# A change to a kernel

A Trainium2 kernel in raw Bass. Each change is traced through the code before it is run; then its result is given, and at the end why.

## The inputs

From the reference program:

~~~python
D_MODEL = 1024
BATCH = 1
SEQ = 512
DEPTH = 2
HEAD_DIM = 64
N_HEADS_DIL = 6
N_HEADS_DSA = 4
N_HEADS_MLA = 6
MIX_WIDTH = (N_HEADS_DIL + N_HEADS_DSA + N_HEADS_MLA) * HEAD_DIM
DILATIONS = ((128, 1), (512, 4), (2048, 16))
IDX_HEADS = 8
IDX_DIM = 64
DSA_TOPK = 256
Q_BLOCK = 128
MLA_Q_RANK = 256
MLA_KV_RANK = 128
MLA_NOPE = 64
MLA_ROPE = 32
MLA_V = 64
ROPE_THETA = 10000.0
N_BUCKETS = 32
MAX_DISTANCE = 2048
N_BIAS_HEADS = N_HEADS_DIL + N_HEADS_DSA
N_EXPERTS = 64
TOP_K = 8
EXPERT_FF = 256
SHARED_FF = 256
ROUTED_SCALE = 2.5
MOE_BLOCK = 128
DN_ALPHA = (2 * DEPTH) ** 0.25
DN_BETA = (8 * DEPTH) ** -0.25
LN_EPS = 1e-5
RMS_EPS = 1e-6
IN_SIZES = (
    N_HEADS_DIL * HEAD_DIM, N_HEADS_DIL * HEAD_DIM, N_HEADS_DIL * HEAD_DIM,
    N_HEADS_DSA * HEAD_DIM, N_HEADS_DSA * HEAD_DIM, N_HEADS_DSA * HEAD_DIM,
    IDX_HEADS * IDX_DIM, IDX_DIM, IDX_HEADS,
    MLA_Q_RANK, MLA_KV_RANK, MLA_ROPE,
)
VALUE_SEGMENTS = (2, 5)
IN_WIDTH = sum(IN_SIZES)
~~~

The reference program's inputs, by name, type and shape:

~~~text
x: float32 [1, 512, 1024]
positions: int32 [1, 512]
w_in: float32 [2, 1024, 2920]
mla_q_norm: float32 [2, 256]
mla_w_uq: float32 [2, 256, 576]
mla_kv_norm: float32 [2, 128]
mla_w_ukv: float32 [2, 128, 768]
w_out: float32 [2, 1024, 1024]
ln1_g: float32 [2, 1024]
ln1_b: float32 [2, 1024]
router_w: float32 [2, 1024, 64]
router_bias: float32 [2, 64]
exp_w1: float32 [2, 64, 1024, 256]
exp_w3: float32 [2, 64, 1024, 256]
exp_w2: float32 [2, 64, 256, 1024]
sh_w1: float32 [2, 1024, 256]
sh_w3: float32 [2, 1024, 256]
sh_w2: float32 [2, 256, 1024]
ln2_g: float32 [2, 1024]
ln2_b: float32 [2, 1024]
rel_bias: float32 [32, 10]
~~~

## The kernel

This version passes the check below. Parts that the changes do not touch are left out, as marked.

~~~python
import math
from contextlib import ExitStack
import numpy as np
import concourse.bass as bass
import concourse.mybir as mybir
from concourse.alu_op_type import AluOpType as ALU
F32 = mybir.dt.float32
I32 = mybir.dt.int32
F32R = mybir.dt.float32r
BF16 = mybir.dt.bfloat16
ACT = mybir.ActivationFunctionType
AX = mybir.AxisListType
P = 128
D, SEQ, DEPTH = 1024, 512, 2
NT = SEQ // P
KD = D // P
HD = 64
H_DIL, H_DSA, H_MLA = 6, 4, 6
DILATIONS = ((128, 1), (512, 4), (2048, 16))
H_IDX = 8
# ... lines 21 to 28 left out
SCALE = HD ** -0.5
# ... lines 30 to 32 left out
CAP = P
# ... lines 34 to 47 left out
CHUNKS = ((C_IW, REST_WIDTH // 2), (C_IW + REST_WIDTH // 2, REST_WIDTH // 2), (C_IK, HD), (C_IQ, 256), (C_IQ + 256, 256),
          (0, 256), (256, 256), (512, 256), (C_DV, 192), (C_DV + 192, 192),
          (C_SQ, 256), (C_SK, 256), (C_SV, 256))
CHUNK_MAX = 256
# ... lines 52 to 54 left out
PEN_AT = {1: 0, 2: 2 * P, 3: 5 * P}
# ... lines 56 to 89 left out
def _places():
    j, held = np.arange(CAP), np.zeros(CAP)
# ... lines 92 to 94 left out
    held[b6 * 64 + b5 * 32 + b4 * 16 + b3 * 8 + b2 * 4 + b1 * 2 + b0] = j
    return held
def _named(ctx, nc, names):
    return {n: ctx.enter_context(nc.semaphore(n)) for n in names.split()}
def _two_views(nc, ctx, name, shape):
    at = -(-nc.sbuf_base // 32) * 32
    loaded = ctx.enter_context(nc.sbuf_tensor(name, shape, F32))
    return loaded, nc.alloc_sbuf_tensor_at(name + "_lo", shape, F32R, offset=at)
# ... lines 103 to 108 left out
def _load_first_chunk(sp, d, sb, l, landed):
    w = d["w_in"][bass.ds(l, 1)].rearrange("o (p k) c -> p (o k) c", k=KD)
    c0, n = CHUNKS[0]
    sp.dma_start(sb["w_chunk"][:], w[:, :, c0:c0 + n]).then_inc(landed, 16)
def _setup(nc, d, sb):
    with ExitStack() as ctx:
        S = _named(ctx, nc, "consts_in x_in table_in positions_in bias_psum bias_row bias_row_out flip0_in flip1_in flip2_in flip3_in flip4_in mask_in bias_turned bias_out bias_stored "
# ... lines 116 to 128 left out
        ps = ctx.enter_context(nc.psum_tensor("ps_bias", [P, 2, 512], F32))
# ... lines 130 to 132 left out
        with nc.Block() as block:
# ... lines 134 to 164 left out
            def _(pe):
                pe.wait_ge(S["table_in"], 48)
                for c in range(2):
                    pe.matmul(ps[0:10, c, 0:half], raw[:], onehot[:, c * half:(c + 1) * half],
# ... lines 169 to 178 left out
            def _(dve):
                dve.wait_ge(S["table_in"], 48)
                for c in range(2):
                    dve.wait_ge(S["bias_psum"], c + 1)
                    dve.scalar_tensor_tensor(out=brow[:, c * half:(c + 1) * half], in0=ps[0:10, c, 0:half],
# ... lines 184 to 198 left out
                    i.then_inc(S["angle"], 1)
                    steps += 1
                    dve.wait_ge(S["angle"], steps)
                dve.wait_ge(S["angle"], steps)
                done(dve.tensor_scalar(turns[:], sines, 1.0 / (2 * math.pi), None, ALU.mult))
                done(dve.tensor_copy(turns_i[:], turns[:]))
                done(dve.tensor_copy(turns[:], turns_i[:]))
                c1 = 6.28125
                c2 = float(np.float32(round((2 * math.pi - c1) * 2 ** 21) / 2 ** 21))
                c3 = 2 * math.pi - c1 - c2
                for part in (c1, c2, c3):
                    done(dve.scalar_tensor_tensor(out=sines, in0=turns[:], scalar=-part, in1=sines,
                                                  op0=ALU.mult, op1=ALU.add))
                done(dve.tensor_scalar(ang[:, :, 0, :], sines, math.pi / 2, None, ALU.add))
                done(dve.tensor_scalar(turns[:], ang[:, :, 0, :], math.pi, -2 * math.pi, ALU.is_gt, ALU.mult))
                done(dve.tensor_tensor(ang[:, :, 0, :], ang[:, :, 0, :], turns[:], ALU.add))
                lim = 3.1415925
                dve.tensor_scalar(ang[:], ang[:], lim, -lim, ALU.min, ALU.max).then_inc(S["quarter"], 1)
            @block.scalar
            def _(act):
                act.wait_ge(S["quarter"], 1)
                act.activation(sb["rope"][:], ang[:], ACT.Sin).then_inc(S["sines"], 1)
                for h in range(10):
                    act.wait_ge(S["bias_turned"], h + 1)
                    act.copy(bias[:, h, :], ps_f[h % 4][:]).then_inc(S["bias_out"], 1)
        _restart(nc, S)
def _units():
    u = [("xT", k) for k in range(KD)]
# ... lines 227 to 236 stand in the diff
    return u
BANKS1 = 8
LOWER_AT = {(3, 8): 7, (2, 0): 8, (2, 10): 9, (1, 6): 10}
def _projections(nc, d, sb, l):
    units = _units()
    place = {x: i for i, x in enumerate(units)}
    chunk_of = {"rest": lambda x: x[1], "ik": lambda x: IK_CHUNK, "iq": lambda x: 3 + x[1] // 2,
                "dqk": lambda x: 5 + x[1] // 2, "dv": lambda x: 8 + x[1], "sqk": lambda x: 10 + x[1] // 2,
                "sv": lambda x: 12}
    last_use = {chunk_of[x[0]](x): u for u, x in enumerate(units) if x[0] in chunk_of}
# ... lines 247 to 253 stand in the diff
        w_lo = ctx.enter_context(nc.sbuf_tensor("w_lo", [P, 2, KD, CHUNK_MAX], F32R))
        xT_hi = ctx.enter_context(nc.sbuf_tensor("xT_hi", [P, KD, SEQ], F32R))
        xT_lo = ctx.enter_context(nc.sbuf_tensor("xT_lo", [P, KD, SEQ], F32R))
        w_uq = ctx.enter_context(nc.sbuf_tensor("w_uq", [P, 2, H_MLA * MQ], F32))
# ... lines 258 to 269 stand in the diff
        score = ctx.enter_context(nc.sbuf_tensor("score", [P, PEN_COLUMNS], F32))
        top8 = ctx.enter_context(nc.sbuf_tensor("top8", [P, 8], F32))
        ms = ctx.enter_context(nc.sbuf_tensor("ms", [P, 2, NT], F32))
        ps = [ctx.enter_context(nc.psum_tensor(f"pp{i}", [P, 512], F32)) for i in range(BANKS1)]
        x_sb = sb["x"]
        junk = score
        ident = sb["ident"][:]
        iw = lambda i, g: rest[:, i, g:g + 1]
        cq = rest[:, :, C_CQ - REST0:C_CKV - REST0]
        ckv = rest[:, :, C_CKV - REST0:C_KR - REST0]
        kraw = rest[:, :, C_KR - REST0:IN_WIDTH - REST0]
        cos, sin = sb["rope"][:, :, 0, :], sb["rope"][:, :, 1, :]
        with nc.Block() as block:
            @block.sync
            def _(sp):
                w = d["w_in"][bass.ds(l, 1)].rearrange("o (p k) c -> p (o k) c", k=KD)
                def chunk(c):
                    if c >= 2:
                        sp.wait_ge(S["w_lo"], c)
                    c0, n = CHUNKS[c]
                    sp.dma_start(wbuf[:, :, 0:n], w[:, :, c0:c0 + n]).then_inc(S["w_in"], 16)
                chunk(1)
                sp.dma_start(g_q[:], d["mla_q_norm"][bass.ds(l, 1)].rearrange("o (j p) -> p (o j)", p=P), allow_slow_non_contiguous=True).then_inc(S["small_in"], 16)
                sp.dma_start(g_kv[:], d["mla_kv_norm"][bass.ds(l, 1)].rearrange("o (j p) -> p (o j)", p=P), allow_slow_non_contiguous=True).then_inc(S["small_in"], 16)
                sp.dma_start(w_uq[:], d["mla_w_uq"][bass.ds(l, 1)].rearrange("o (j p) c -> p (o j) c", p=P)).then_inc(S["small_in"], 16)
                sp.dma_start(w_ukv[:].rearrange("p h a c -> p (h a c)"),
                             d["mla_w_ukv"][bass.ds(l, 1)].rearrange("o p c -> p (o c)")).then_inc(S["small_in"], 16)
                for c in range(2, len(CHUNKS)):
                    if c == len(CHUNKS) - 1:
                        sp.wait_ge(sb["out_stored"], (l + 1) * (16 * NT))
                    chunk(c)
            @block.tensor
            def _(pe):
                waited = set()
                for u, x in enumerate(units):
                    kind = x[0]
# ... lines 306 to 311 stand in the diff
                        pe.wait_ge(S["w_lo"], c + 1)
                        wc_hi, wc_lo = w_hi[:, c % 2], w_lo[:, c % 2]
                    if kind == "xT":
                        for t in range(NT):
                            mm = pe.transpose(out[:, t * P:(t + 1) * P], x_sb[:, t, x[1]::KD], ident)
                    elif kind in ("rest", "dv", "sv"):
                        t = x[-1]
                        n = CHUNKS[c][1]
                        rows = slice(t * P, (t + 1) * P)
                        for k in range(KD):
                            if x == ("rest", 0, 0):
                                pe.wait_ge(S["unit_out"], k + 1)
                                pe.wait_ge(S["xT_lo"], k + 1)
                            pe.matmul(out[:, 0:n], xT_hi[:, k, rows], wc_hi[:, k, 0:n], start=(k == 0), stop=False)
                            pe.matmul(out[:, 0:n], xT_hi[:, k, rows], wc_lo[:, k, 0:n], start=False, stop=False)
                            mm = pe.matmul(out[:, 0:n], xT_lo[:, k, rows], wc_hi[:, k, 0:n],
                                           start=False, stop=(k == KD - 1))
                    elif kind in ("ik", "iq", "dqk", "sqk"):
                        m = x[1] % 2 if kind != "ik" else 0
                        cols = slice(m * P, (m + 1) * P)
                        for k in range(KD):
                            pe.matmul(out[:, :], wc_hi[:, k, cols], xT_hi[:, k, :], start=(k == 0), stop=False)
                            pe.matmul(out[:, :], wc_hi[:, k, cols], xT_lo[:, k, :], start=False, stop=False)
                            mm = pe.matmul(out[:, :], wc_lo[:, k, cols], xT_hi[:, k, :],
                                           start=False, stop=(k == KD - 1))
                    elif kind in ("cqT", "ckvT"):
                        if x == ("cqT", 0):
                            pe.wait_ge(S["latent_ready"], 2 * NT)
                        for t in range(NT):
                            src = cq[:, t, x[1] * P:(x[1] + 1) * P] if kind == "cqT" else ckv[:, t, :]
# ... lines 342 to 352 stand in the diff
                            pe.wait_ge(S["unit_out"], place[("ckvT",)] + 1)
                            pe.wait_ge(S["small_in"], 64)
                        n = H_MLA * MQ // 2
                        for j in range(2):
                            mm = pe.matmul(out[:, 0:n], cqT[:, j, t * P:(t + 1) * P],
                                           w_uq[:, j, c2 * n:(c2 + 1) * n], start=(j == 0), stop=(j == 1))
                    elif kind == "kn":
                        mm = pe.matmul(out[0:HD, :], w_ukv[:, x[1], 0, :], ckvT[:, :], start=True, stop=True)
                    elif kind == "mv":
                        mm = pe.matmul(out[:, 0:H_MLA * HD].rearrange("p (h c) -> p h c", c=HD),
                                       ckvT[:, x[1] * P:(x[1] + 1) * P], w_ukv[:, :, 1, :],
                                       start=True, stop=True)
                    elif kind == "qT":
                        if x[1] == 0:
                            pe.wait_ge(S["q_roped"], 2)
                        for t in range(NT):
                            mm = pe.transpose(out[0:MQ, t * P:(t + 1) * P], q_tm[:, t, x[1], :], ident)
                    elif kind == "krT":
                        pe.wait_ge(S["k_roped"], 2)
                        pe.wait_ge(S["kr_zero"], 1)
                        for t in range(NT):
                            mm = pe.transpose(out[0:MQ, t * P:(t + 1) * P], kr[:, t, :], ident)
                    mm.then_inc(S["unit_made"], 1)
            def halves(c):
                n = CHUNKS[c][1]
                if c == IK_CHUNK:
                    twice = lambda w: w[:, c % 2, :, 0:2 * n].rearrange("p k (a c) -> p k a c", a=2)
                    return wbuf[:, :, 0:n].unsqueeze(2).to_broadcast([P, KD, 2, n]), twice(w_hi), twice(w_lo)
                raw = wbuf if c else sb["w_chunk"]
                return raw[:, :, 0:n], w_hi[:, c % 2, :, 0:n], w_lo[:, c % 2, :, 0:n]
            @block.scalar
            def _(act):
                def upper(c):
                    if c:
                        act.wait_ge(S["w_in"], 16 * c)
                    if c >= 2:
                        act.wait_ge(S["unit_made"], last_use[c - 2] + 1)
                    raw, hi, lo = halves(c)
                    act.copy(hi, raw).then_inc(S["w_hi"], 1)
                upper(0)
                for u, x in enumerate(units):
                    kind = x[0]
                    src = ps[u % BANKS1]
                    act.wait_ge(S["unit_made"], u + 1)
                    if kind == "xT":
                        o = act.copy(xT_hi[:, x[1], :], src[:, :])
                    elif kind == "rest":
# ... lines 400 to 408 stand in the diff
                        o = act.activation(cqT[:, x[1], :], src[:, :], ACT.Copy, scale=g_q[:, x[1]:x[1] + 1])
# ... lines 410 to 416 stand in the diff
                        o = act.activation(rel[:, n % 2, 0:w], src[:, 0:w], ACT.Relu)
                    elif kind == "mq":
                        hh = H_MLA // 2
                        o = act.copy(q_tm[:, x[1], x[2] * hh:(x[2] + 1) * hh, :].rearrange("p h c -> p (h c)"),
                                     src[:, 0:hh * MQ])
                    elif kind == "kn":
                        o = act.copy(sb["mkT"][0:HD, x[1], :], src[0:HD, :])
                    elif kind == "mv":
                        o = act.copy(sb["mv"][:, x[1], :], src[:, 0:H_MLA * HD])
                    elif kind == "qT":
                        o = act.copy(sb["mqT"][0:MQ, x[1], :], src[0:MQ, :])
                    elif kind == "krT":
                        o = act.copy(sb["mkT"][HD:MQ, :, :],
                                     src[HD:MQ, :].unsqueeze(1).to_broadcast([ROPE, H_MLA, SEQ]))
                    elif kind == "dqk":
                        o = act.copy(sb["dqkT"][:, x[1], :], src[:, :])
                    elif kind == "dv":
                        o = act.copy(sb["dv"][:, x[2], x[1] * 192:x[1] * 192 + 192], src[:, 0:192])
                    elif kind == "sqk":
                        o = act.copy(sb["sqkT"][:, x[1], :], src[:, :])
                    elif kind == "sv":
                        o = act.copy(sb["sv"][:, x[1], :], src[:, 0:256])
                    o.then_inc(S["unit_out"], 1)
                    if u in split_after:
                        upper(split_after[u])
                    if x == ("rest", 1, NT - 1):
                        act.wait_ge(S["unit_out"], u + 1)
                        for t in range(NT):
                            if t:
# ... lines 446 to 452 left out
                        act.activation(ms[:], ms[:], ACT.Sqrt).then_inc(S["root"], 1)
            @block.vector
            def _(dve):
                steps = 0
                def step(i):
                    nonlocal steps
                    i.then_inc(S["dve_step"], 1)
                    steps += 1
                    dve.wait_ge(S["dve_step"], steps)
                def lower(c):
                    dve.wait_ge(S["w_hi"], c + 1)
                    raw, hi, lo = halves(c)
                    dve.tensor_tensor(lo, raw, hi.bitcast(F32), ALU.subtract).then_inc(S["w_lo"], 1)
                dve.memset(kr[:, :, 0:HD], 0.0).then_inc(S["kr_zero"], 1)
                lower(0)
                for k in range(KD):
                    dve.wait_ge(S["unit_out"], k + 1)
                    dve.tensor_tensor(xT_lo[:, k, :], ps[k][:], xT_hi[:, k, :].bitcast(F32), ALU.subtract
                                      ).then_inc(S["xT_lo"], 1)
                for c in range(1, 4):
                    lower(c)
                dve.wait_ge(S["squares"], 2 * NT)
                for j, n in enumerate((RQ, RKV)):
                    dve.tensor_scalar(ms[:, j, :], ms[:, j, :], 1.0 / n, RMS_EPS, ALU.mult, ALU.add
                                      ).then_inc(S["mean_squares"], 1)
                dve.wait_ge(S["root"], 1)
                step(dve.reciprocal(ms[:], ms[:]))
                for t in range(NT):
                    dve.tensor_scalar(cq[:, t, :], cq[:, t, :], ms[:, 0, t:t + 1], None, ALU.mult
# ... lines 482 to 489 stand in the diff
                    sc = score[:, PEN_AT[i]:PEN_AT[i] + w]
                    for g in range(H_IDX):
                        dve.wait_ge(S["unit_out"], place[("idx", i, g)] + 1)
                        if g == 0:
                            o = dve.tensor_scalar(sc, rel[:, n % 2, 0:w], iw(i, g), None, ALU.mult)
                        else:
                            dve.wait_ge(S["rel_used"], n)
                            o = dve.scalar_tensor_tensor(out=sc, in0=rel[:, n % 2, 0:w], scalar=iw(i, g),
                                                         in1=sc, op0=ALU.mult, op1=ALU.add)
                        o.then_inc(S["rel_used"], 1)
                        n += 1
                    dve.wait_ge(S["rel_used"], n)
                    diag = score[:, PEN_AT[i] + w - P:PEN_AT[i] + w]
                    step(dve.tensor_tensor(diag, diag, sb["mask"][:, SEQ - P:SEQ], ALU.add))
                for i in (3, 2, 1):
                    w = P * (i + 1)
                    sc = score[:, PEN_AT[i]:PEN_AT[i] + w]
                    for q in range(TOPK_KEYS // 8):
                        if (i, q) in LOWER_AT:
                            lower(LOWER_AT[i, q])
                        step(dve.max(top8[:], sc))
                        step(dve.match_replace(sc, top8[:], sc, TAKEN))
                    dve.tensor_scalar(sb["pen"][:, PEN_AT[i]:PEN_AT[i] + w], sc, TAKEN / 2, NEG, ALU.is_gt, ALU.mult)
                for c in range(11, len(CHUNKS)):
                    lower(c)
            @block.gpsimd
            def _(pool):
                steps = 0
# ... lines 518 to 523 left out
                def rope(lo, hi, out_lo, out_hi, c, s, r, done):
# ... lines 525 to 528 left out
                    pool.tensor_tensor(out_lo, out_lo, r[1], ALU.subtract).then_inc(done, 1)
# ... lines 530 to 533 left out
                pool.wait_ge(S["unit_out"], place[("rest", 1, NT - 1)] + 1)
                rope(kraw[:, :, 0:half], kraw[:, :, half:ROPE], kr[:, :, HD:HD + half], kr[:, :, HD + half:MQ],
                     cos, sin, [rot[:, j, :, 0, :] for j in range(2)], S["k_roped"])
                pool.wait_ge(S["unit_out"], place[("mq", NT - 1, 1)] + 1)
                bc = lambda a: a.unsqueeze(2).to_broadcast([P, NT, H_MLA, half])
                lo, hi = q_tm[:, :, :, NOPE:NOPE + half], q_tm[:, :, :, NOPE + half:MQ]
# ... lines 540 to 542 left out
def _attention(nc, d, sb, l):
    heads = ([("mla", h) for h in range(H_MLA)] + [("dil", h) for h in range(H_DIL)]
             + [("dsa", h) for h in range(H_DSA)])
    column = {"dil": 0, "dsa": H_DIL, "mla": H_DIL + H_DSA}
    units = [(kind, h, i) for kind, h in heads for i in range(NT)]
    NU = len(units)
    NS, NP, NTB = 3, 3, 2
    PADS = 4
    with ExitStack() as ctx:
        S = _named(ctx, nc, "scores_made logits_out probs_out turned probsT_out heads_made head_out "
# ... lines 553 to 568 left out
        at = PEN_AT
        def q_of(kind, h, i):
            cols = slice(i * P, (i + 1) * P)
# ... lines 572 to 580 left out
        def v_of(kind, h, j):
            return sb[{"dil": "dv", "dsa": "sv", "mla": "mv"}[kind]][:, j, h * HD:(h + 1) * HD]
        def bias_of(kind, h, i):
# ... lines 584 to 588 left out
            return dsa_bias[:, h, at[i]:at[i] + w]
        with nc.Block() as block:
# ... lines 591 to 597 left out
            def _(pe):
                def scores(u):
                    kind, h, i = units[u]
# ... lines 601 to 607 left out
                def turn(u):
                    kind, h, i = units[u]
# ... lines 610 to 613 left out
                def values(u):
                    kind, h, i = units[u]
# ... lines 616 to 619 left out
                    for j in range(i + 1):
                        mm = pe.matmul(ps_o[n % 2][:, i, 0:HD], probsT[:, u % NTB, j * P:(j + 1) * P],
                                       v_of(kind, h, j), start=(j == 0), stop=(j == i))
                    mm.then_inc(S["heads_made"], 1)
                scores(0)
                scores(1)
                for u in range(NU):
                    if u + 2 < NU:
                        scores(u + 2)
# ... lines 629 to 633 left out
            def _(dve):
                def head_out(n):
# ... lines 636 to 640 left out
                    c = (column[kind] + h) * HD
                    dve.tensor_tensor(o_sb[:, :, c:c + HD], ps_o[n % 2][:, :, 0:HD],
                                      recip[:, NT * n:NT * n + NT].unsqueeze(2).to_broadcast([P, NT, HD]),
                                      ALU.mult).then_inc(S["head_out"], 1)
                for u, (kind, h, i) in enumerate(units):
# ... lines 646 to 660 left out
            def _(act):
                def probs_t(u):
                    w = P * (units[u][2] + 1)
# ... lines 664 to 666 left out
                    act.copy(probsT[:, u % NTB, 0:w], ps_t[u % NTB][:, 0:w]).then_inc(S["probsT_out"], 1)
                for u, (kind, h, i) in enumerate(units):
# ... lines 669 to 678 left out
            def _(pool):
                def pad(n):
# ... lines 681 to 686 left out
                    a = HD * (h % 2)
                    src = sb["dqkT" if kind == "dil" else "sqkT"]
                    pool.tensor_copy(q_pad[a:a + HD, n % PADS, :], src[a:a + HD, h // 2, :]).then_inc(S["q_padded"], 1)
# ... lines 690 to 695 left out
                for h in range(H_DSA):
                    for i in range(1, NT):
                        w = P * (i + 1)
                        pool.tensor_tensor(dsa_bias[:, h, at[i]:at[i] + w], bias[:, H_DIL + h, SEQ - w:SEQ],
# ... lines 700 to 730 left out
def _mix_and_route(nc, d, sb, l):
    with ExitStack() as ctx:
        S = _named(ctx, nc, NORM_SEMS + " norm_in small_in shared_in oT_made oT_out mixed mix_read x1_ready x1_out x1T_made x1T_out "
                            "logits_made exps up_made silu_out gated out_hi out_lo oT_low rows_cleared hot_ready picked_made index_ready "
                            "rows0_in rows1_in rows2_in ahead_in mask_ready pos_made route_step tables square_in tokens")
        T = lambda name, shape, dt=F32: ctx.enter_context(nc.sbuf_tensor(name, shape, dt))
# ... lines 737 to 748 left out
        left, gate, place = sel, e, sel
# ... lines 750 to 752 left out
        ps = lambda name, shape: ctx.enter_context(nc.psum_tensor(name, shape, F32))
        ps_a, ps_mix, ps_x = ps("ps_a", [P, KD, P]), ps("ps_mix", [P, D]), ps("ps_x", [P, KD, P])
        ps_r, ps_c = ps("ps_r", [P, 2, NT, NE]), ps("ps_c", [P, 512])
        flat_a, flat_x = (q[:].rearrange("p k c -> p (k c)") for q in (ps_a, ps_x))
        early = SEQ - P
# ... lines 758 to 763 left out
        with nc.Block() as block:
            @block.sync
            def _(sp):
# ... lines 767 to 770 left out
                sp.dma_start(rb[:], row("router_bias", NE)).then_inc(S["small_in"], 16)
                sp.dma_start(rw[:], d["router_w"][bass.ds(l, 1)].rearrange("o (p k) e -> p (o k) e", k=KD)).then_inc(S["small_in"], 16)
                for j, name in enumerate(("sh_w1", "sh_w3")):
# ... lines 774 to 802 left out
            def _(pe):
# ... lines 804 to 810 left out
                def mix(t):
# ... lines 812 to 814 left out
                    for k in range(KD):
# ... lines 816 to 818 left out
                        for c in range(2):
                            out, cols = ps_mix[:, c * 512:(c + 1) * 512], slice(c * 512, (c + 1) * 512)
# ... lines 821 to 831 left out
                def router(t):
                    pe.wait_ge(S["x1T_out"], t + 1)
                    pe.wait_ge(S["small_in"], 32)
# ... lines 835 to 868 left out
                shared_up(0, 0, early)
                turn_x(NT - 1)
                pe.wait_ge(S["row_sum"], NT)
                shared_up(2, 0, early)
                router(NT - 1)
                shared_up(1, 0, early)
# ... lines 875 to 883 left out
                shared_up(3, 0, early)
                for q in (0, 2):
                    shared_up(q, early, SEQ).then_inc(S["up_made"], 1)
# ... lines 887 to 889 left out
                for q in (1, 3):
                    shared_up(q, early, SEQ).then_inc(S["up_made"], 1)
                pick(2)
            @block.scalar
            def _(act):
                def copy_o(t):
# ... lines 896 to 898 left out
                    act.copy(oT_hi[:, t % 2].rearrange("p k c -> p (k c)"), flat_a).then_inc(S["oT_out"], 1)
                def upper(q):
                    act.copy(w_out_hi[:, 2 * q:2 * q + 2, :], w_out[:, 2 * q:2 * q + 2, :]).then_inc(S["out_hi"], 1)
                def copy_x(t):
                    act.wait_ge(S["x1T_made"], t + 1)
                    act.copy(x1T[:, :, t * P:(t + 1) * P], ps_x[:]).then_inc(S["x1T_out"], 1)
# ... lines 905 to 925 left out
            def _(dve):
# ... lines 927 to 932 left out
                def lower_o(t):
                    dve.wait_ge(S["oT_out"], t + 1)
                    dve.tensor_tensor(oT_lo[:, t % 2].rearrange("p k c -> p (k c)"), flat_a,
                                      oT_hi[:, t % 2].rearrange("p k c -> p (k c)").bitcast(F32), ALU.subtract
                                      ).then_inc(S["oT_low"], 1)
                def lower(q):
                    dve.wait_ge(S["out_hi"], q + 1)
                    dve.tensor_tensor(w_out_lo[:, 2 * q:2 * q + 2, :], w_out[:, 2 * q:2 * q + 2, :],
                                      w_out_hi[:, 2 * q:2 * q + 2, :].bitcast(F32), ALU.subtract).then_inc(S["out_lo"], 1)
                lower(0)
                lower_o(0)
                lower(1)
                lower_o(1)
                lower(2)
                lower(3)
# ... lines 948 to 952 left out
                dve.tensor_tensor(parts[:, :, :, IDX_LOW], token, parts[:, :, :, IDX], ALU.subtract).then_inc(S["tokens"], 1)
# ... lines 954 to 968 left out
                dve.wait_ge(S["small_in"], 32)
# ... lines 970 to 982 left out
                for q in range(3):
                    step(dve.tensor_copy(parts[:, :, :, GATES + q], gate[:]))
                    if q < 2:
                        step(dve.tensor_tensor(gate[:], gate[:], parts[:, :, :, GATES + q], ALU.subtract))
                for t in range(NT):
                    o = dve.tensor_tensor_scan(place[:, t, :], mask[:, t, :], mask[:, t, :], 0.0, ALU.add, ALU.max)
                step(o)
                for t in range(NT):
                    o = dve.tensor_scalar(place[:, t, :], place[:, t, :], sb["row"][:, PLACE_AT + t:PLACE_AT + t + 1], None, ALU.add)
                step(o)
                step(dve.tensor_copy(parts[:, :, :, DEST], place[:]))
                dve.tensor_tensor(parts[:, :, :, DEST_LOW], place[:], parts[:, :, :, DEST], ALU.subtract).then_inc(S["tables"], 1)
# ... lines 995 to 998 left out
                step(dve.tensor_scalar(posm[:], posm[:], NOT_ROUTED, None, ALU.subtract))
# ... lines 1000 to 1033 left out
                step(dve.tensor_scalar(posm[:, :, 0:FIRST + 1], posm[:, :, 0:FIRST + 1], float(CAP), None, ALU.subtract))
# ... lines 1035 to 1072 left out
def _experts(nc, d, sb, l, last):
    with ExitStack() as ctx:
        S = _named(ctx, nc, "up0_in up1_in up2_in up3_in dn0_in dn1_in dn2_in dn3_in hot_ready picked_made index_ready "
# ... lines 1076 to 1078 left out
        T = lambda name, shape, dt=F32: ctx.enter_context(nc.sbuf_tensor(name, shape, dt))
# ... lines 1080 to 1102 left out
        with nc.Block() as block:
# ... lines 1104 to 1151 left out
            def _(pe):
# ... lines 1153 to 1171 left out
                def up(x, part):
# ... lines 1173 to 1180 left out
                    for k in range(HALF * part, HALF * part + HALF):
                        hi, lo = rowsT_hi[:, b, k, :], rowsT_lo[:, b, k, :]
                        w_hi, w_lo = w13_hi[:, :, k, :], w13_lo[x.slot][:, :, k, :]
                        pe.matmul(ps_up[b][0:CAP], hi, w_hi, start=(k == 0), stop=False)
                        pe.matmul(ps_up[b][0:CAP], hi, w_lo, start=False, stop=False)
                        mm = pe.matmul(ps_up[b][0:CAP], lo, w_hi, start=False, stop=(k == KD - 1))
# ... lines 1187 to 1195 left out
                def down(x):
# ... lines 1197 to 1201 left out
                    for c in range(2):
                        for j in range(2):
                            y_out, cols = ps_y[0:CAP, c * 512:(c + 1) * 512], slice(c * 512, (c + 1) * 512)
                            hi, lo = hiddenT_hi[:, b, j, :], hiddenT_lo[:, b, j, :]
                            w_hi, w_lo = w2_hi[:, b, j, cols], w2_lo[x.slot][:, j, cols]
                            pe.matmul(y_out, hi, w_hi, start=(j == 0), stop=False)
                            pe.matmul(y_out, hi, w_lo, start=False, stop=False)
                            mm = pe.matmul(y_out, lo, w_hi, start=False, stop=(j == 1))
# ... lines 1210 to 1225 left out
                def shared(t):
                    for c in range(2):
                        cols = slice(c * 512, (c + 1) * 512)
# ... lines 1229 to 1238 left out
            def _(dve):
                def hots(x):
# ... lines 1241 to 1248 left out
                    if x.n_at_least(FIRST + 2):
                        column = posm[:, :, bass.ds((x + -1).expert, 1)]
                        dve.wait_ge(S["hot_ready"], x.n - FIRST - 1)
                        dve.tensor_scalar(column, column, float(CAP), None, ALU.subtract).then_inc(S["shifted"], 1)
# ... lines 1253 to 1265 left out
                def up_lo(x, half):
                    k = slice(HALF * half, HALF * half + HALF)
                    dve.wait_ge(S["up_hi_b" if half else "up_hi_a"], x.n + 1)
                    dve.tensor_tensor(w13_lo[x.slot][:, :, k, :], w13[x.slot][:, :, k, :], w13_hi[:, :, k, :].bitcast(F32),
                                      ALU.subtract).then_inc(S["up_lo_b" if half else "up_lo_a"], 1)
                def dn_lo(x):
                    dve.wait_ge(S["dn_hi"], x.n + 1)
                    dve.tensor_tensor(w2_lo[x.slot], w2[x.slot], w2_hi[:, x.slot % 2].bitcast(F32), ALU.subtract
                                      ).then_inc(S["dn_lo"], 1)
                def rows_lo(x):
                    b = x.slot % 2
                    for half, k in enumerate((slice(0, HALF), slice(HALF, KD))):
                        dve.wait_ge(S["rows_hi_b" if half else "rows_hi_a"], x.n + 1)
                        o = dve.tensor_tensor(rowsT_lo[:, b, k, :], ps_t[:, k, 0:CAP], rowsT_hi[:, b, k, :].bitcast(F32),
                                              ALU.subtract)
                    o.then_inc(S["rows_lo"], 1)
                def hidden_lo(x):
                    b = x.slot % 2
                    dve.wait_ge(S["hidden_hi"], x.n + 1)
                    dve.tensor_tensor(hiddenT_lo[:, b], ps_h[:, 0:2, 0:CAP], hiddenT_hi[:, b].bitcast(F32), ALU.subtract
# ... lines 1286 to 1306 left out
            def _(act):
                def up_hi(x, half):
                    k = slice(HALF * half, HALF * half + HALF)
# ... lines 1310 to 1313 left out
                    act.copy(w13_hi[:, :, k, :], w13[x.slot][:, :, k, :]).then_inc(S["up_hi_b" if half else "up_hi_a"], 1)
                def dn_hi(x):
# ... lines 1316 to 1319 left out
                    act.copy(w2_hi[:, x.slot % 2], w2[x.slot]).then_inc(S["dn_hi"], 1)
                def rows_hi(x):
# ... lines 1322 to 1325 left out
                    act.copy(rowsT_hi[:, b, 0:HALF, :], ps_t[:, 0:HALF, 0:CAP]).then_inc(S["rows_hi_a"], 1)
                    act.copy(rowsT_hi[:, b, HALF:KD, :], ps_t[:, HALF:KD, 0:CAP]).then_inc(S["rows_hi_b"], 1)
                def hidden_hi(x):
# ... lines 1329 to 1331 left out
                    act.copy(hiddenT_hi[:, x.slot % 2], ps_h[:, 0:2, 0:CAP]).then_inc(S["hidden_hi"], 1)
# ... lines 1333 to 1364 left out
def _second_norm(nc, d, sb, l):
    with ExitStack() as ctx:
        S = _named(ctx, nc, NORM_SEMS + " first_in " + " ".join(f"y{t}a_in y{t}b_in y{t}c_in" for t in range(NT))
                   + " half_step half_summed summed x_ready")
        QUARTER, HALF = TOPK // 4, TOPK // 2
        T = lambda name, shape: ctx.enter_context(nc.sbuf_tensor(name, shape, F32))
# ... lines 1371 to 1376 left out
        ps = sb["ps_sum"]
        ident = sb["ident"][:]
        x = sb["x"]
        with nc.Block() as block:
# ... lines 1381 to 1393 left out
            def _(pe):
                halves = [slice(0, 512), slice(512, 1024)]
                for t in range(NT):
                    for part, slots in (("a", (HALF,)), ("b", range(QUARTER)), ("c", range(QUARTER, HALF))):
                        pe.wait_ge(S[f"y{t}{part}_in"], 16)
                        for cols in halves:
                            for s in slots:
                                mm = pe.matmul(ps[t][:, cols], ident, got[:, t, s, cols], start=False, stop=(s == HALF - 1))
# ... lines 1402 to 1408 left out
            def _(dve):
# ... lines 1410 to 1422 left out
                for t in range(NT):
                    if t + 1 < NT:
                        rest(t + 1)
                    dve.wait_ge(S["half_summed"], t + 1)
                    dve.wait_ge(S["summed"], t + 1)
                    dve.scalar_tensor_tensor(out=r[:, t % 2, :], in0=half[:, t % 2, :], scalar=1.0, in1=ps[t][:, :],
                                             op0=ALU.mult, op1=ALU.add, accum_out=st[:, 0, t:t + 1]
                                             ).then_inc(S["row_sum"], 1)
                    _norm_mean(dve, S, st, t)
                    _norm_centre(dve, S, r[:, t % 2, :], st, gain, x[:, t, :], t)
                    _norm_variance(dve, S, st, t)
                    _norm_scale(dve, S, st, shift, x[:, t, :], t, S["x_ready"])
        _restart(nc, S)
def trunk(nc, d, out):
    with ExitStack() as ctx:
        T = lambda name, shape, dt=F32: ctx.enter_context(nc.sbuf_tensor(name, shape, dt))
        d["x1_rows"] = nc.dram_tensor("x1_rows", [SEQ, D], F32).ap()
        d["y_rows"] = nc.dram_tensor("y_rows", [PLACES, D], F32).ap()
        d["bias_rows"] = nc.dram_tensor("bias_rows", [10, SPAN + 1], F32).ap()
        d["bias_tiles"] = nc.dram_tensor("bias_tiles", [P, 10, SEQ], F32).ap()
        sb = {"x": T("x_sb", [P, NT, D]),
              "mask": T("mask", [P, SEQ]), "ident": T("ident", [P, P]), "w_chunk": T("w_chunk", [P, KD, CHUNK_FIRST]),
              "row": T("row", [P, PLACE_AT + NT]), "rope": T("rope", [P, NT, 2, ROPE // 2]),
              "number": T("number", [P, CAP], BF16), "ones": T("ones", [P, CAP + PART], BF16), "laps_more": T("laps_more", [P, 1], I32)}
        sb["out_stored"] = ctx.enter_context(nc.semaphore("out_stored"))
        d["out"] = out
        _setup(nc, d, sb)
        with nc.Fori(0, DEPTH) as l:
            with ExitStack() as kept:
                with ExitStack() as routed:
# ... lines 1453 to 1458 stand in the diff
                               "mv": M("mv", [P, NT, H_MLA * HD]), "pen": M("pen", [P, PEN_COLUMNS])}
                        _projections(nc, d, sb, l)
                        sb |= {"posm": right("posm", [P, NT, NE]), "hot": right("hot", [P, 2, NT, CAP], BF16),
                               "index": right("index", [P, LAP, 2], I32), "gate": right("gate", [P, LAP])}
                        right("region", [P, NT * D + KD * D])
                        at = nc.sbuf_top
                        view = lambda name, shape, dt, offset: nc.alloc_sbuf_tensor_at(name, shape, dt, offset=at + offset)
                        behind = NT * D * 4
                        sb |= {"o": view("o_sb", [P, NT, D], F32, 0), "w_out": view("w_out_sb", [P, KD, D], F32, behind)}
                        w2_next, w13_next = [P, 2, 2, D], [P, 2, 2, KD, FF]
                        _attention(nc, d, sb, l)
                    sb["shared"] = kept.enter_context(nc.sbuf_tensor("shared", [P, 2, SEQ], F32))
                    sb["rows"] = kept.enter_context(nc.sbuf_tensor("rows", [P, SLOTS, D], F32))
                    sb["parts"] = routed.enter_context(nc.sbuf_tensor("parts", [P, NT, NE, PART], BF16))
                    for name, dt in (("", F32), ("_lo", F32R)):
                        sb["w13_next" + name] = view("w13_next" + name, w13_next, dt, behind)
                        sb["w2_next" + name] = view("w2_next" + name, w2_next, dt, 0)
                    w13 = _two_views(nc, routed, "w13", [P, 2, 2, KD, FF])
                    w2 = _two_views(nc, routed, "w2_first", [P, 2, D])
                    for name, up, down in zip(("", "_lo"), w13, w2):
                        sb["w13" + name] = [up[:, 0], up[:, 1], sb["w13_next" + name][:, 0], sb["w13_next" + name][:, 1]]
                        sb["w2" + name] = [down[:], sb["w2_next" + name][:, 0], sb["w2_next" + name][:, 1]]
                    sb["w_out_lo"] = view("w_out_lo", [P, KD, D], F32R, behind)
                    sb["w_out_hi"] = w13[1][:].rearrange("p s a k f -> p (s a k f)").rearrange("p (k c) -> p k c", k=KD)
                    sb["oT_lo"] = w2[1][:].rearrange("p j (k c) -> p (j k) c", c=P).rearrange("p (s k) c -> p s k c", s=2)
                    _mix_and_route(nc, d, sb, l)
                    more = nc.values_load(sb["laps_more"][0:1, 0:1], min_val=0, max_val=(MAX_PASSES - 1) * (NE // LAP))
                    more_laps = nc.alloc_registers("more_laps")
                    nc.regs_alu(more_laps, more, 0, op=ALU.max)
                    more = nc.snap(more_laps, min_val=0, max_val=(MAX_PASSES - 1) * (NE // LAP))
                    last = nc.snap(more + (NE // LAP - 1))
                    sb["ps_sum"] = [kept.enter_context(nc.psum_tensor(f"ps_sum{t}", [P, D], F32)) for t in range(NT)]
# ... lines 1491 to 1496 left out
_INS = ["x", "positions", "w_in", "mla_q_norm", "mla_w_uq", "mla_kv_norm", "mla_w_ukv", "w_out", "ln1_g", "ln1_b",
        "router_w", "router_bias", "exp_w1", "exp_w3", "exp_w2", "sh_w1", "sh_w3", "sh_w2", "ln2_g", "ln2_b", "rel_bias"]
def kernel(**inputs):
# ... lines 1500 to 1504 left out
    d = {n: nc.dram_tensor(n, a.shape, mybir.dt.from_np(a.dtype), kind="ExternalInput").ap() for n, a in arrays.items()}
# ... lines 1506 to 1509 left out
~~~

## The check

Each version is built for the chip and then run in the instruction-level simulator with its race detector on. The run must end, and the outputs must be finite and agree with the reference within bounds. A version can fail by a data race, a semaphore race, a deadlock, NaN or inf, wrong values, a read of memory that it has not written, or a refusal by the build. The simulator fills memory that was never written with NaN and refuses most reads of bytes that still belong to an earlier tile.

## Change 1, to the kernel above

~~~diff
--- before.py
+++ after.py
@@ -227,10 +227,12 @@
     u += [("rest", 0, t) for t in range(NT)] + [("rest", 1, t) for t in range(NT)]
     u += [("ik",)] + [("iq", m) for m in range(4)]
     u += [("cqT", j) for j in range(2)] + [("ckvT",)]
-    u += [("idx", i, g) for i in (3, 2, 1) for g in range(H_IDX)]
-    u += [("mq", t, c) for t in range(NT) for c in range(2)]
+    scores = [("idx", i, g) for i in (3, 2, 1) for g in range(H_IDX)]
+    latent = [("mq", t, c) for t in range(NT) for c in range(2)]
+    latent += [("kn", h) for h in range(H_MLA)] + [("mv", t) for t in range(NT)]
+    for n, x in enumerate(scores):
+        u += [x] + latent[n:n + 1]
     u += [("dqk", m) for m in range(6)]
-    u += [("kn", h) for h in range(H_MLA)] + [("mv", t) for t in range(NT)]
     u += [("qT", h) for h in range(H_MLA)] + [("krT",)]
     u += [("dv", c, t) for c in range(2) for t in range(NT)]
     u += [("sqk", m) for m in range(4)] + [("sv", t) for t in range(NT)]
@@ -247,7 +249,7 @@
     split_after = {last_use[c - 2]: c for c in range(2, len(CHUNKS))}
     split_after[place[("rest", 0, 1)]] = 1
     with ExitStack() as ctx:
-        S = _named(ctx, nc, "w_in w_hi w_lo xT_lo small_in unit_made unit_out rel_used "
+        S = _named(ctx, nc, "w_in w_hi w_lo xT_lo small_in unit_made unit_out rel_used iq_hi iq_lo ik_low "
                             "squares mean_squares root latent_ready dve_step q_roped k_roped pool_step kr_zero rest_zero")
         wbuf = ctx.enter_context(nc.sbuf_tensor("wbuf", [P, KD, CHUNK_MAX], F32))
         w_hi = ctx.enter_context(nc.sbuf_tensor("w_hi", [P, 2, KD, CHUNK_MAX], F32R))
@@ -258,12 +260,11 @@
         w_ukv = ctx.enter_context(nc.sbuf_tensor("w_ukv", [P, H_MLA, 2, HD], F32))
         g_q = ctx.enter_context(nc.sbuf_tensor("g_q", [P, 2], F32))
         g_kv = ctx.enter_context(nc.sbuf_tensor("g_kv", [P, 1], F32))
-        ikT = ctx.enter_context(nc.sbuf_tensor("ikT", [P, SEQ], F32))
+        iq_at, ik_hi, ik_lo = sb["iq_stacks"], sb["ik_hi"], sb["ik_lo"]
         rest = ctx.enter_context(nc.sbuf_tensor("rest", [P, NT, IN_WIDTH - REST0], F32))
         cqT = ctx.enter_context(nc.sbuf_tensor("cqT", [P, 2, SEQ], F32))
         ckvT = ctx.enter_context(nc.sbuf_tensor("ckvT", [P, SEQ], F32))
         q_tm = ctx.enter_context(nc.sbuf_tensor("q_tm", [P, NT, H_MLA, MQ], F32))
-        iqT = q_tm[:].rearrange("p t h c -> p (t h c)")[:, 0:4 * SEQ].rearrange("p (m s) -> p m s", m=4)
         rot = ctx.enter_context(nc.sbuf_tensor("rot", [P, 2, NT, H_MLA, ROPE // 2], F32))
         kr = ctx.enter_context(nc.sbuf_tensor("kr", [P, NT, MQ], F32))
         rel = ctx.enter_context(nc.sbuf_tensor("rel", [P, 2, SEQ], F32))
@@ -306,6 +307,11 @@
                     out = ps[u % BANKS1]
                     if u >= BANKS1:
                         pe.wait_ge(S["unit_out"], u - BANKS1 + 1)
+                        held = units[u - BANKS1]
+                        if held[0] == "ik":
+                            pe.wait_ge(S["ik_low"], 1)
+                        if held[0] == "iq":
+                            pe.wait_ge(S["iq_lo"], held[1] + 1)
                     if kind in chunk_of and chunk_of[kind](x) not in waited:
                         c = chunk_of[kind](x)
                         waited.add(c)
@@ -342,11 +348,14 @@
                             mm = pe.transpose(out[:, t * P:(t + 1) * P], src, ident)
                     elif kind == "idx":
                         i, g = x[1:]
+                        w = P * (i + 1)
                         if x == ("idx", 3, 0):
-                            pe.wait_ge(S["unit_out"], place[("iq", 3)] + 1)
-                        a = HD * (g % 2)
-                        mm = pe.matmul(out[:, 0:P * (i + 1)], iqT[a:a + HD, g // 2, i * P:(i + 1) * P],
-                                       ikT[a:a + HD, 0:P * (i + 1)], start=True, stop=True)
+                            pe.wait_ge(S["ik_low"], 1)
+                        if i == NT - 1 and g % 2 == 0:
+                            pe.wait_ge(S["iq_lo"], g // 2 + 1)
+                        queries = iq_at[:, g, (i - 1) * P:i * P]
+                        pe.matmul(out[:, 0:w], queries, ik_hi[:, 0:w], start=True, stop=False)
+                        mm = pe.matmul(out[:, 0:w], queries, ik_lo[:, 0:w], start=False, stop=True)
                     elif kind == "mq":
                         t, c2 = x[1:]
                         if x == ("mq", 0, 0):
@@ -400,9 +409,10 @@
                         c0, n = CHUNKS[x[1]]
                         o = act.copy(rest[:, x[2], c0 - REST0:c0 - REST0 + n], src[:, 0:n])
                     elif kind == "ik":
-                        o = act.copy(ikT[:, :], src[:, :])
+                        o = act.copy(ik_hi[:, :], src[:, :])
                     elif kind == "iq":
-                        o = act.copy(iqT[:, x[1], :], src[:, :])
+                        act.copy(iq_at[0:HD, 2 * x[1], :], src[0:HD, P:SEQ]).then_inc(S["iq_hi"], 1)
+                        o = act.copy(iq_at[HD:P, 2 * x[1] + 1, :], src[HD:P, P:SEQ])
                     elif kind == "cqT":
                         if x[1] == 0:
                             act.wait_ge(S["small_in"], 64)
@@ -410,7 +420,7 @@
                     elif kind == "ckvT":
                         o = act.activation(ckvT[:, :], src[:, :], ACT.Copy, scale=g_kv[:, 0:1])
                     elif kind == "idx":
-                        n = u - place[("idx", 3, 0)]
+                        n = (NT - 1 - x[1]) * H_IDX + x[2]
                         if n >= 2:
                             act.wait_ge(S["rel_used"], n - 1)
                         w = P * (x[1] + 1)
@@ -482,8 +492,23 @@
                                       ).then_inc(S["latent_ready"], 1)
                     dve.tensor_scalar(ckv[:, t, :], ckv[:, t, :], ms[:, 1, t:t + 1], None, ALU.mult
                                       ).then_inc(S["latent_ready"], 1)
-                for c in range(4, 7):
-                    lower(c)
+                def lower_iq(m):
+                    u = place[("iq", m)]
+                    low, high, src = slice(0, HD), slice(HD, P), ps[u % BANKS1]
+                    dve.wait_ge(S["unit_out"], u + 1)
+                    dve.wait_ge(S["iq_hi"], m + 1)
+                    dve.tensor_tensor(iq_at[high, 2 * m, :], src[low, P:SEQ], iq_at[low, 2 * m, :].bitcast(F32), ALU.subtract)
+                    dve.tensor_tensor(iq_at[low, 2 * m + 1, :], src[high, P:SEQ], iq_at[high, 2 * m + 1, :].bitcast(F32),
+                                      ALU.subtract).then_inc(S["iq_lo"], 1)
+                dve.wait_ge(S["unit_out"], place[("ik",)] + 1)
+                dve.tensor_tensor(ik_lo[:], ps[place[("ik",)] % BANKS1][:], ik_hi[:].bitcast(F32), ALU.subtract).then_inc(S["ik_low"], 1)
+                lower(4)
+                lower_iq(0)
+                lower_iq(1)
+                lower(5)
+                lower_iq(2)
+                lower_iq(3)
+                lower(6)
                 n = 0
                 for i in (3, 2, 1):
                     w = P * (i + 1)
@@ -1453,6 +1478,10 @@
                     right = lambda name, shape, dt=F32: routed.enter_context(nc.sbuf_tensor(name, shape, dt, side="right"))
                     with ExitStack() as mixer:
                         M = lambda name, shape: mixer.enter_context(nc.sbuf_tensor(name, shape, F32))
+                        at = -(-nc.sbuf_base // 32) * 32
+                        early = lambda name, shape, offset: nc.alloc_sbuf_tensor_at(name, shape, F32R, offset=at + offset)
+                        sb |= {"iq_stacks": early("iq_stacks", [P, H_IDX, SEQ - P], 0), "ik_hi": early("ik_hi", [P, SEQ], 6 * SEQ * 4),
+                               "ik_lo": early("ik_lo", [P, SEQ], 7 * SEQ * 4)}
                         sb |= {"dqkT": M("dqkT", [P, 6, SEQ]), "sqkT": M("sqkT", [P, 4, SEQ]),
                                "dv": M("dv", [P, NT, H_DIL * HD]), "sv": M("sv", [P, NT, H_DSA * HD]),
                                "mqT": M("mqT", [P, H_MLA, SEQ]), "mkT": M("mkT", [P, H_MLA, SEQ]),
~~~

### Trace

1. The diff, hunk by hunk.
 - `_units`: `mq`, `kn` and `mv` units are interleaved after `idx` units; `dqk` follows.
 - Semaphores `iq_hi iq_lo ik_low` are added.
 - `ikT` (2 KiB) goes, and `iqT`, a view of `q_tm`, goes; `iq_at`, `ik_hi`, `ik_lo` come from `sb`.
 - PE: extra bank waits where the held unit is `ik` or `iq`.
 - PE `idx`: one fp32 matmul over 64 rows becomes two F32R matmuls over 128 rows.
 - ACT: `ik` and `iq` write the new buffers; `idx` computes `n` from its indices.
 - DVE: `lower_iq`, the `ik_lo` subtraction, and a new order around `lower(4..6)`.
 - `trunk`: three fixed-address F32R tensors at the left base before `dqkT`.

2. Unit numbers. `xT` 0–7, `rest` 8–15, `ik` 16, `iq` 17–20, `cqT` 21–22, `ckvT` 23. There are 24 scores and 8+6+4 = 18 latents, so pairs fill 24–59: `idx` n at 24+2n and latent n at 25+2n for n < 18. `mq` takes 25–39 (odd), `kn` 41–51, `mv` 53–59. The last six `idx` are 60–65, `dqk` 66–71, then `qT`. No unit is lost or doubled, since `latent[n:n + 1]` is empty from n = 18.

3. Bank reuse. Unit 16 is in bank 0, units 17–20 in banks 1–4. Are they overwritten before DVE has read the raw sums? Unit 24 is the next in bank 0: `held` is `ik`, so PE waits `ik_low` 1. Unit 25 (bank 1) waits `iq_lo` 1, unit 26 waits 2, 27 waits 3, 28 waits 4. Before DVE reads, it waits `unit_out` u+1, which ACT's last copy from that bank raises. ACT and DVE therefore do not meet in a bank, and PE returns only after DVE. The PSUM collision named by the Trainium skill's PSUM page does not arise.

4. Do two unguarded instructions stand behind one increment? ACT does `act.copy(iq_at[0:HD, ...])` with `iq_hi`, then the second copy raises `unit_out`; DVE waits on both. In `lower_iq` only the second subtraction raises `iq_lo`. The Trainium skill's PSUM page calls the ScalarE and VectorE queues strict FIFO, so the second's completion covers the first. The two subtractions write different bytes and neither reads the other's output.

5. Operands of `lower_iq`. For even heads, in0 is PSUM at partition 0, in1 is SBUF at partition 0, and the output is SBUF at partition 64. Is a moved output legal, and can it hang? The Trainium skill's VectorE page counts a dangerous instruction only where two SBUF tensor inputs start in different quadrants; here there is one SBUF input, and both inputs start alike. The same page tracks input and output start quadrants separately and holds an instruction when they change. Only one tensor input is PSUM. F32R output with `.bitcast(F32)` input matches `dve.tensor_tensor(lo, raw, hi.bitcast(F32), ALU.subtract)`.

6. Arithmetic. `halves(2)` duplicates the 64 `ik` columns, so the `ik` result holds the same keys in rows 0–63 and 64–127. `iq_at[:, 2m]` is high part in rows 0–63, low part in rows 64–127; `iq_at[:, 2m+1]` is the reverse. A 128-row contraction against `ik_hi` gives (hi+lo)·ik_hi, and the second matmul adds (hi+lo)·ik_lo, giving the full product. Columns hold queries 128–511: i = 3 reads 256:384, i = 1 reads 0:128, matching `P:SEQ`. `start=True` then `start=False, stop=True` in one bank, adjacent on PE, is one group. Widths are 512, 384, 256, all within a bank. All eight heads, both halves, and all 512 key columns are written before use: `ik_low` and `iq_lo` g//2+1 are waited for at i = 3, and PE order carries i = 2 and 1.

7. Chunk pipeline: does the new DVE order close a cycle? `split_after` gives chunk 4 after unit 16, chunk 5 after 18, chunk 6 after 20.
 - DVE waits `unit_out` 17; ACT raises it before `upper(4)`.
 - `lower(4)` needs `upper(4)`, which needs `w_in` 64; SP's chunk 4 waits `w_lo` 4, raised by `lower(3)` earlier.
 - `lower_iq(0)`, `(1)` need units 17 and 18, whose chunk 3 needs `w_lo` 4.
 - `lower(5)`: `upper(5)` needs `w_in` 80; chunk 5 waits `w_lo` 5, from `lower(4)`.
 - Units 19 and 20 need `w_lo` 5. `lower_iq(3)` waits `unit_out` 21, raised before `upper(6)` blocks.
 - `lower(6)` needs `w_in` 96; chunk 6 waits `w_lo` 6, from `lower(5)`.
 - `cqT` at unit 21 waits `latent_ready` 8, and those increments precede the `ik` subtraction.
 The order unwinds.

8. The `rel` ring. With the old formula u−24, n would have counted latents too; the new n is 0 to 23. ACT at n = 2 (unit 28) waits `rel_used` 1; at n = 23 (unit 65) it waits 22. DVE consumes n in the same order, waiting `unit_out` place+1. Latents between need only ACT. Top-k's `lower(7)` needs `upper(7)` after unit 67; by then DVE has done all 24 scores, so ACT gets there.

9. Latents moved early. `mq` (0,0) at 25 waits `unit_out` 24 and `small_in` 64, which also covers `kn` and `mv` later on PE. `q_tm` no longer holds `iqT`, so writing it between scores harms nothing. Pool's second rope waits for `place[("mq", NT - 1, 1)] + 1` = 40 and all eight ACT copies are before that. `qT` still waits `q_roped` 2.

10. Aliased bytes. `iq_stacks` is 8·384·4 = 12288 bytes, exactly `dqkT` (6·512·4). `ik_hi` and `ik_lo` at 12288 and 14336 fall on `sqkT` planes 0 and 1. Can `dqk` overwrite queries still in use? ACT's copy of unit 66 waits `unit_made` 67, after every `idx` matmul through 65; the Trainium skill's TensorE page says matmuls complete in program order. DVE's reads finished before `iq_lo` 4, which PE waited on. `sqk` comes later still. `mkT` and `mv`, written by the early latents, lie beyond these bytes.

11. Loop carry and builder. In layer 1 these bytes are written from unit 16 instead of at `dqk`. The body of `_restart` and the earlier phases' tails are left out; the printed lines show no transfer outstanding onto them. The three tensors are placed before `dqkT` exists, whereas `_two_views` places its alias afterwards; the allocator's body is not printed, and `_two_views` likewise rounds `sbuf_base` to 32. Space falls by `ikT`. The lambda `early` uses `at` before it is reassigned for `view`.

12. Nothing found fails. The riskiest new access is `lower_iq` reading PSUM long after ACT's copy, closed by `pe.wait_ge(S["iq_lo"], held[1] + 1)`; next is the alias with `dqkT`, closed by ACT's `unit_made` wait. The remaining doubt is in the unseen allocator and loop tail. The forecast is a pass.

Verdict before the run: it passes the check (chance of passing: 88 in 100).

### Result

The version passed the check.

## Why change 1 passed

A near version read memory that it had not written, or went out of bounds:

~~~text
RuntimeError: Attempt to read data for sbuf tensor rel (id: 53) accessed memory that's uninitialized
~~~

From that version to this one:

~~~diff
--- before.py
+++ after.py
@@ -421,5 +421,5 @@
                         o = act.activation(ckvT[:, :], src[:, :], ACT.Copy, scale=g_kv[:, 0:1])
                     elif kind == "idx":
-                        n = u - place[("idx", 3, 0)]
+                        n = (NT - 1 - x[1]) * H_IDX + x[2]
                         if n >= 2:
                             act.wait_ge(S["rel_used"], n - 1)
~~~

The change interleaves `mq`, `kn` and `mv` units among the scores, while `rel` has two slots chosen by `n % 2` on both sides. DVE counts scores only, with `n += 1`; ACT must count the same way. The line that keeps this is `n = (NT - 1 - x[1]) * H_IDX + x[2]`, which gives 0 to 23 whatever stands between scores.

The near version kept `n = u - place[("idx", 3, 0)]`. The second score is unit 26, so n is 2. Its wait, `rel_used` 1, is met by DVE's first score, and ACT then writes slot 0 again. DVE's own n is 1 and it reads `rel[:, 1, 0:w]`, which nothing has written: up to unit 60 every score sits at an even distance. That fits the message, which names `rel` as uninitialized, though not the instruction. Before the interleaving, consecutive scores were consecutive units, which made the old formula right. The rule comes from the code; the check's error on an uninitialized read exposes the breach.

The aliases also hold: the three early tensors fill 16384 bytes, `dqkT` and two planes of `sqkT`, and ACT's first `dqk` copy waits for `unit_made` 67, after the last score.

On a chip. No chip run of this version is shown, and a pass in the simulator leaves that open.

The trace in hindsight. The forecast was right. Step 8 decided it: it recounted n under both formulas and saw that the old one counts latents, though it did not name the unwritten slot 1 that the near run met. Step 12 ranked the PSUM reads and the `dqkT` alias as riskiest; the near run shows the `rel` index was a place that did break. Step 11 rested on left-out lines, the loop tail and the allocator; the pass settles that neither broke the check in the simulator.

To carry over. When units are interleaved into a list, recompute every index derived from a unit's position, and check that writer and reader of a slotted buffer still count the same items, as with `rel` here.
